# A change to a kernel

A Trainium2 kernel in Tile. Each change is traced through the code before it is run; then its result is given, and at the end why.

## The inputs

From the reference program:

~~~python
D_MODEL = 1024
BATCH = 1
SEQ = 512
DEPTH = 1
CHUNK = 64
N_META = 16
DC = D_MODEL
CONF_K = 31
DN_HEADS = 8
DN_DK = 128
DN_DV = 128
DN_CONV_K = 4
D_FF = 2816
FFN_CONV_K = 3
N_BRANCH = 2
EPS = 1e-6
HK = DN_HEADS * DN_DK
HV = DN_HEADS * DN_DV
D_IN = 2 * DC + 2 * HK + 2 * HV + 2 * DN_HEADS + N_BRANCH * D_MODEL
kernel_name = 'hybrid_conformer_gdn_convffn_block'
_drawn_inputs = setup_inputs
def setup_inputs(seed: int = 0) -> dict:
    key = jax.random.key(seed)
    ks = jax.random.split(key, 24)
    f32 = jnp.float32
    def nrm(k, shape, scale):
        return scale * jax.random.normal(k, shape, f32)
    dt = jnp.exp(jax.random.uniform(ks[11], (DEPTH, DN_HEADS), f32, math.log(1e-3), math.log(1e-1)))
    return {
        'x': nrm(ks[0], (BATCH, SEQ, D_MODEL), 1.0),
        'meta_tokens': nrm(ks[1], (N_META, D_MODEL), 1.0),
        'norm_mix_w': 1.0 + nrm(ks[2], (DEPTH, D_MODEL), 0.02),
        'w_in': nrm(ks[3], (DEPTH, D_MODEL, D_IN), D_MODEL ** -0.5),
        'b_gate': nrm(ks[4], (DEPTH, N_BRANCH * D_MODEL), 0.1),
        'conf_dw_w': nrm(ks[5], (DEPTH, CONF_K, DC), CONF_K ** -0.5),
        'conf_dw_b': nrm(ks[6], (DEPTH, DC), 0.02),
        'conf_ln_w': 1.0 + nrm(ks[7], (DEPTH, DC), 0.02),
        'conf_ln_b': nrm(ks[8], (DEPTH, DC), 0.02),
        'w_conf_out': nrm(ks[9], (DEPTH, DC, D_MODEL), DC ** -0.5),
        'dn_conv_w': nrm(ks[10], (DEPTH, DN_CONV_K, 2 * HK + HV), DN_CONV_K ** -0.5),
        'dn_A_log': jnp.log(jax.random.uniform(ks[12], (DEPTH, DN_HEADS), f32, 1.0, 16.0)),
        'dn_dt_bias': dt + jnp.log(-jnp.expm1(-dt)),
        'dn_norm_w': 1.0 + nrm(ks[13], (DEPTH, DN_DV), 0.02),
        'w_dn_out': nrm(ks[14], (DEPTH, HV, D_MODEL), HV ** -0.5),
        'w_out': nrm(ks[15], (DEPTH, D_MODEL, D_MODEL), D_MODEL ** -0.5),
        'norm_ffn_w': 1.0 + nrm(ks[16], (DEPTH, D_MODEL), 0.02),
        'w_up': nrm(ks[17], (DEPTH, D_MODEL, 2 * D_FF), D_MODEL ** -0.5),
        'ffn_dw_w': nrm(ks[18], (DEPTH, FFN_CONV_K, 2 * D_FF), FFN_CONV_K ** -0.5),
        'ffn_dw_b': nrm(ks[19], (DEPTH, 2 * D_FF), 0.02),
        'w_down': nrm(ks[20], (DEPTH, D_FF, D_MODEL), D_FF ** -0.5),
        'norm_final_w': 1.0 + nrm(ks[21], (D_MODEL,), 0.02),
    }
def setup_inputs(seed=0):
    import zlib
    import numpy as np
    out = dict(_drawn_inputs(seed))
    spreads = {}
    factors = {'norm_mix_w': 4.151,
     'b_gate': 3.171,
     'conf_dw_b': 27.336,
     'conf_ln_w': 57.832,
     'conf_ln_b': 64.0,
     'dn_norm_w': 8.0,
     'norm_ffn_w': 13.556,
     'ffn_dw_b': 13.377,
     'norm_final_w': 7.534}
    for name, (base, spread) in spreads.items():
        noise = np.random.default_rng([zlib.crc32(name.encode()), seed]).standard_normal(out[name].shape)
        drawn = base * np.exp(spread * noise) if base else spread * noise
        out[name] = __import__('jax').numpy.asarray(drawn.astype(out[name].dtype))
    for name, factor in factors.items():
        out[name] = (out[name] * factor).astype(out[name].dtype)
    return out
~~~

## The kernel

This version passes the check below. Parts that the changes do not touch are left out, as marked.

~~~python
import heapq
from contextlib import ExitStack, contextmanager
import numpy as np
import concourse.bacc as bacc
import concourse.bass as bass
import concourse.tile as tile
from concourse import mybir
from concourse.bass_utils import run_bass_kernel_spmd
F32 = mybir.dt.float32
F32R = mybir.dt.float32r
AF = mybir.ActivationFunctionType
ALU = mybir.AluOpType
AX = mybir.AxisListType
PSUM = bass.MemoryType.PSUM
DRAM = bass.MemoryType.DRAM
P = 128
D = 1024
KT = D // P
META = 16
SEQ = 512
T = META + SEQ
H = 8
CH = 128
NC = SEQ // CH
KCONF = 31
DFF = 2816
FT = DFF // P
EPS = 1e-6
PAD = 4
T0 = 12
TW = T - T0
HW = TW // 2
ROW = T + PAD
_COLS = [('mix', 8), ('cw', 8 * KCONF), ('cb', 8), ('lw', 8), ('lb', 8), ('dw', 24 * 4), ('bg', 16),
         ('nf', 8), ('fw', 2 * FT * 3), ('fb', 2 * FT), ('nl', 8), ('dn', 1), ('al', 8), ('dt', 8)]
COL = {}
# ... lines 37 to 40 left out
NPAR = _o
C_ID, C_TRI, C_MASK, C_ONE, C_SEL, C_EPS = 0, 128, 256, 384, 512, 1024
C_EPSDN = C_EPS + 1
NCST = C_EPS + 2
class Tl:
    def __init__(self, plan, space, tag, shape, dt, name, bufs=None):
        self.plan, self.space, self.tag, self.shape, self.dt, self.name = plan, space, tag, shape, dt, name
        self.row = int(np.prod(shape[1:]))
        self.hist, self.ops, self.real, self.left = [], 0, None, 0
class Vw:
    def __init__(self, tl, ap, path=()):
        self.tl, self.ap, self.path = tl, ap, path
    def _go(self, name, *a, **k):
        return Vw(self.tl, getattr(self.ap, name)(*a, **k), self.path + ((name, a, k),))
    def __getitem__(self, key):
        return self._go("__getitem__", key)
    def rearrange(self, *a, **k):
        return self._go("rearrange", *a, **k)
    def unsqueeze(self, *a):
        return self._go("unsqueeze", *a)
    def broadcast_to(self, *a):
        return self._go("broadcast_to", *a)
    def bitcast(self, dt):
        return Vw(self.tl, self.ap, self.path + (("bitcast", (dt,), {}),))
    @property
    def shape(self):
        return self.ap.shape
    @property
    def n(self):
        return int(np.prod(self.ap.shape[1:]))
    def box(self):
        dims, off, row = list(self.ap.ap), self.ap.offset, self.tl.row
        if self.tl.space == "dram":
            return (0, 1, off, off + sum((n - 1) * s for s, n in dims) + 1)
        p0, f0 = divmod(off, row)
        pn = dims[0][1] if dims[0][0] == row else 1
        rest = dims[1:] if dims[0][0] == row else dims
        return (p0, p0 + pn, f0, f0 + sum((n - 1) * s for s, n in rest) + 1)
    def make(self):
        r = self.tl.plan.real(self.tl)
        for name, a, k in self.path:
            r = getattr(r, name)(*a, **k)
        return r
class Op:
    _fields = ("eng", "fn", "a", "k", "prio", "deps", "succ", "late", "wait", "cost", "ready", "end", "tiles", "lat", "table")
class Rec:
    def __init__(self, plan, eng):
        self.plan, self.eng = plan, eng
    def __getattr__(self, fn):
        return lambda *a, **k: self.plan.add(self.eng, fn, a, k)
TABLES = {'Exp': ('exp',), 'Tanh': ('exp', 'silu'), 'Silu': ('silu',), 'Sqrt': ('sqrt',)}
AHEAD = {'PE': 3000, 'DVE': 3000, 'ACT': 3000, 'POOL': 400, 'SP': 400}
LAT = {'PE': 190, 'DVE': 200, 'ACT': 210, 'POOL': 250, 'SP': 60}
SAME = {'PE': 0, 'DVE': 62, 'ACT': 110, 'POOL': 100, 'SP': 0}
def hit(a, b):
    return a[0] < b[1] and b[0] < a[1] and a[2] < b[3] and b[2] < a[3]
def covers(a, b):
    return a[0] <= b[0] and a[1] >= b[1] and a[2] <= b[2] and a[3] >= b[3]
class Plan:
    def __init__(self, slots):
        self.stand = bacc.Bacc("TRN2", target_bir_lowering=False, num_devices=1)
        self.ops, self.prio, self.slots, self.count, self.late = [], 0, slots, 0, False
    def tile(self, space, tag, shape, dt=F32, name="t"):
        t = Tl(self, space, tag, list(shape), dt, name)
        self.count += 1
        return Vw(t, self.stand.dram_tensor(f"s{self.count}", tuple(shape), F32).ap())
    @contextmanager
    def at(self, by):
        self.prio, self.late = self.prio + by, True
        yield
        self.prio, self.late = self.prio - by, False
    def add(self, eng, fn, a, k):
        o = Op()
        o.eng, o.fn, o.a, o.k, o.prio, o.late = eng, fn, a, k, self.prio, self.late
        self.prio += 1
        i = len(self.ops)
        writes = [v for n, v in k.items() if n in ("out", "accum_out") and isinstance(v, Vw)]
        args = [v for v in list(a) + list(k.values()) if isinstance(v, Vw)]
        if "out" not in k:
            writes.append(a[0])
        reads = [v for v in args if not any(v is w for w in writes)]
        deps, o.tiles = set(), []
        for v in args:
            if v.tl not in o.tiles:
                o.tiles.append(v.tl)
                v.tl.left += 1
        for vs, w in ((reads, False), (writes, True)):
            for v in vs:
                b, h = v.box(), v.tl.hist
                for bb, j, ww in h:
                    if (w or ww) and j != i and hit(b, bb):
                        deps.add(j)
                if w:
                    h[:] = [x for x in h if x[1] == i or not covers(b, x[0])]
                h.append((b, i, w))
        o.deps, o.succ, o.table = deps, [], None
        o.cost, o.lat = self.price(eng, fn, a, k, writes[0])
        if eng == "ACT" and fn == "activation":
            o.table = TABLES.get(str(k["func"]).split(".")[-1])
        self.ops.append(o)
    def price(self, eng, fn, a, k, out):
        n = out.n
        if eng == "PE":
# ... lines 144 to 147 left out
            if lhs.tl.dt == F32R:
                return n / 2.4 + 0.5, 0
            big = lhs.shape[0] > 64 or lhs.n > 64
            return (max(4 * n / 2.4, 428 if n < 96 else 213) if big else max(1.667 * n, 53)), 0
        if fn == "dma_start":
            return 60, 2100 + n * min(out.shape[0], P) * 4 / 300.0
        aps = sum(isinstance(k.get(x), Vw) for x in ("scalar", "scalar1", "scalar2", "scale", "bias", "mul"))
        src = [v for x, v in k.items() if x.startswith("in") and isinstance(v, Vw)]
        psum = any(v.tl.space == "psum" for v in src + [out])
# ... lines 157 to 162 left out
    def order(self):
# ... lines 164 to 176 left out
        for i, o in enumerate(ops):
            if not o.wait:
                later[o.eng].append((0.0, o.prio, i))
        for e in engs:
            heapq.heapify(later[e])
        out = []
        while len(out) < len(ops):
            best = None
            for e in engs:
# ... lines 186 to 227 left out
                if pick is not None:
                    heapq.heappush(ready[e], pick[1:])
                    if best is None or pick[0] < best[0]:
                        best = (pick[0], e, pick[2], pick[1])
            if best is None:
                left = [i for i, o in enumerate(ops) if not hasattr(o, "end")]
                live = {}
                for v in tend:
                    if v.left and v.tag in slots:
                        live.setdefault(v.tag, []).append(v.name)
                raise RuntimeError(f"no slot left at {len(out)} of {len(ops)}, {max(free.values())}: { {g: (len(slots[g]), sorted(n)) for g, n in live.items()} }; next {[(ops[i].eng, ops[i].fn, [v.name for v in ops[i].tiles], ops[i].wait) for i in left if not ops[i].wait][:12]}")
            t, e, i, p = best
            ready[e].remove((p, i))
# ... lines 241 to 252 left out
            done[i] = 1
            while low < len(ops) and (done[low] or ops[low].late):
                low += 1
            for v in o.tiles:
# ... lines 257 to 262 left out
            for j in o.succ:
                s = ops[j]
                s.ready = max(s.ready, o.end + (SAME[e] if s.eng == e else LAT[e]))
                s.wait -= 1
                if not s.wait:
                    heapq.heappush(later[s.eng], (s.ready, s.prio, j))
        self.total = max(o.end for o in ops)
        return out
    def real(self, t):
        if t.real is None:
            t.real = self.maker(t)
        return t.real
    def emit(self, tc, maker, engines):
        self.maker = maker
        with tc.manual_schedule():
            for i in self.order():
                o = self.ops[i]
                get = lambda v: v.make() if isinstance(v, Vw) else v
                getattr(engines[o.eng], o.fn)(*(get(x) for x in o.a), **{n: get(x) for n, x in o.k.items()})
def program(tc, A, out):
    plan = Plan(SLOTS)
    V, S, G, PE, SY = (Rec(plan, e) for e in ("DVE", "ACT", "POOL", "PE", "SP"))
    def ext(ap):
        t = Tl(plan, "dram", None, list(ap.shape), F32, "ext")
        t.real = ap
        return Vw(t, ap)
    A = {n: ext(ap) for n, ap in A.items()}
    out = ext(out)
    def con(shape, name, space="sb"):
        return plan.tile(space, "con", shape, F32, name)
    def bt(dt=F32, n="bt"):
        return plan.tile("sb", "bt", [P, ROW], dt, n)
    def st(n="st", p=P, w=P):
        return plan.tile("sb", "st", [p, w], F32, n)
    def p2(n="p2"):
        return plan.tile("psum", "p2", [P, 2, 512], F32, n)
    def p1(n="p1"):
        return plan.tile("psum", "p1", [P, 512], F32, n)
    cst = con([P, NCST], "cst")
    par = con([P, NPAR], "par")
    ident = cst[:, C_ID:C_ID + P]
    tri = cst[:, C_TRI:C_TRI + P]
    maskm = cst[:, C_MASK:C_MASK + P]
    ones = cst[:, C_ONE:C_ONE + P]
    sel = [cst[:, C_SEL + g * P:C_SEL + (g + 1) * P] for g in range(4)]
    eps = cst[:, C_EPS:C_EPS + 1]
    epsdn = cst[:, C_EPSDN:C_EPSDN + 1]
    def pc(name, i=0, w=1):
        return par[:, COL[name] + i:COL[name] + i + w]
    def weights(src, n=D):
        w = plan.tile("sb", "wr", [P, D], F32, "wr")
        SY.dma_start(out=w[:, :n], in_=src)
        hi = plan.tile("sb", "wh", [P, D], F32R, "wh")
        lo = plan.tile("sb", "wl", [P, D], F32R, "wl")
        S.copy(out=hi[:, :n], in_=w[:, :n])
        V.tensor_tensor(out=lo[:, :n], in0=w[:, :n], in1=hi.bitcast(F32)[:, :n], op=ALU.subtract)
        return hi, lo
    def gemm(acc, ws, ah, al, ranges, k0=0, kn=None, first=True, last=True):
        wh, wl = ws
        kn = KT if kn is None else kn
        for k in range(kn):
            for j, (w, a) in enumerate(((wh, ah), (wh, al), (wl, ah))):
                for b, (c0, c1) in enumerate(ranges):
                    PE.matmul(acc[:, b, :c1 - c0], lhsT=w[:, k * P:(k + 1) * P], rhs=a[k0 + k][:, c0:c1],
                              start=first and k == 0 and j == 0, stop=last and k == kn - 1 and j == 2)
    def split(src, width, n="x"):
        hi, lo = bt(F32R, n + "h"), bt(F32R, n + "l")
        S.copy(out=hi[:, :width], in_=src)
        V.tensor_tensor(out=lo[:, :width], in0=src, in1=hi.bitcast(F32)[:, :width], op=ALU.subtract)
        return hi, lo
    def tree(ts, width):
        while len(ts) > 1:
            nx = []
            for i in range(0, len(ts), 2):
                t = bt(n="tr")
                V.tensor_tensor(out=t[:, :width], in0=ts[i][:, :width], in1=ts[i + 1][:, :width], op=ALU.add)
                nx.append(t)
            ts = nx
        return ts[0]
    def rstd_rows(s, width, scale, bias):
        q = width // 4
        acc = p1("rs")
        for g in range(4):
            PE.matmul(acc[32 * g:32 * g + 32, :q], lhsT=ones[:, :32], rhs=s[:, g * q:(g + 1) * q], start=True, stop=True)
        r = plan.tile("sb", "rr", [P, 132], F32, "rr")
        S.activation(out=r[:, :q], in_=acc[:, :q], func=AF.Sqrt, bias=bias, scale=scale)
        V.reciprocal(out=r[:, :q], in_=r[:, :q])
        return r
    def rstd_bc(s, width, scale, bias):
        q = width // 4
        r = rstd_rows(s, width, scale, bias)
        acc = p2("rb")
        for g in range(4):
            PE.matmul(acc[:, g // 2, (g % 2) * q:(g % 2 + 1) * q], lhsT=sel[g], rhs=r[:, :q], start=True, stop=True)
        return acc
    def rstd_sb(s, width, scale, bias, n):
        q = width // 4
        r = rstd_rows(s, width, scale, bias)
        t = bt(n=n)
        for b in range(2):
            acc = p1("rc")
            for g in range(2):
                PE.matmul(acc[:, g * q:(g + 1) * q], lhsT=sel[2 * b + g], rhs=r[:, :q], start=True, stop=True)
            S.copy(out=t[:, 2 * b * q:2 * (b + 1) * q], in_=acc[:, :2 * q])
        return t
    def halves(ap, w):
        return ap.rearrange("p (b w) -> p b w", b=2)
    xs, sq = [], []
    for k in range(KT):
        x = bt(n="x")
        SY.dma_start(out=x[:, :T], in_=A['xT'][k])
        xs.append(x)
    SY.dma_start(out=par, in_=A['par'])
    SY.dma_start(out=cst, in_=A['cst'])
    for k in range(KT):
        s = bt(n="sq")
        S.activation(out=s[:, :T], in_=xs[k][:, :T], func=AF.Square)
        sq.append(s)
    rb = rstd_bc(tree(sq, T), T, 1.0 / D, eps)
    uh, ul = [], []
    for k in range(KT):
        u = bt(n="u")
        V.scalar_tensor_tensor(out=halves(u[:, :T], 264), in0=halves(xs[k][:, :T], 264), scalar=pc('mix', k),
                               in1=rb[:, :, :264], op0=ALU.mult, op1=ALU.mult)
        hi, lo = bt(F32R, "uh"), bt(F32R, "ul")
        V.tensor_scalar(out=hi[:, :PAD], in0=cst[:, C_TRI + P - PAD:C_TRI + P], scalar1=0.0, scalar2=None, op0=ALU.mult)
        V.tensor_scalar(out=lo[:, :PAD], in0=cst[:, C_TRI + P - PAD:C_TRI + P], scalar1=0.0, scalar2=None, op0=ALU.mult)
        S.copy(out=hi[:, PAD:], in_=u[:, :T])
        V.tensor_tensor(out=lo[:, PAD:], in0=u[:, :T], in1=hi.bitcast(F32)[:, PAD:], op=ALU.subtract)
        uh.append(hi)
        ul.append(lo)
    V.tensor_scalar(out=pc('cw', 0, 8 * KCONF), in0=pc('cw', 0, 8 * KCONF), scalar1=0.5, scalar2=None, op0=ALU.mult)
    V.tensor_scalar(out=pc('bg', 0, 16), in0=pc('bg', 0, 16), scalar1=0.5, scalar2=None, op0=ALU.mult)
    FULL = ((PAD, PAD + 264), (PAD + 264, PAD + 528))
    HALO = ((0, 268), (264, 532))
    LATE = ((PAD + T0, PAD + T0 + HW), (PAD + T0 + HW, PAD + T))
    MIDR = ((0, HW), (HW, TW))
# ... lines 400 to 402 left out
    S.copy(out=halves(abT[:16, :T], 264), in_=acc[:16, :, :264])
# ... lines 404 to 409 left out
    V.tensor_copy(out=ab[:, :4], in_=abp[:, :64].rearrange("p (n c) -> p n c", c=16))
    V.tensor_copy(out=ab[:META, 4], in_=abp[:META, 64:80])
    def tiny(n):
        return con([P, 5, 8], n)
    a_, m_, e_, s_, s2, po = (tiny(f"g{i}") for i in range(6))
    dtb = pc('dt', 0, 8).unsqueeze(1).broadcast_to([P, 5, 8])
    V.tensor_tensor(out=a_, in0=ab[:, :, 0:8], in1=dtb, op=ALU.add)
    V.tensor_scalar(out=m_, in0=a_, scalar1=0.0, scalar2=None, op0=ALU.max)
    V.scalar_tensor_tensor(out=e_, in0=a_, scalar=-1.0, in1=a_, op0=ALU.mult, op1=ALU.max)
    S.activation(out=e_, in_=e_, func=AF.Exp, scale=-1.0)
    V.tensor_scalar(out=s_, in0=e_, scalar1=2.0, scalar2=None, op0=ALU.add)
    V.reciprocal(out=s_, in_=s_)
    V.tensor_tensor(out=s_, in0=s_, in1=e_, op=ALU.mult)
    V.tensor_tensor(out=s2, in0=s_, in1=s_, op=ALU.mult)
    V.tensor_scalar(out=po, in0=s2, scalar1=1.0 / 19.0, scalar2=None, op0=ALU.mult)
    for d in (17, 15, 13, 11, 9, 7, 5, 3):
        V.scalar_tensor_tensor(out=po, in0=po, scalar=1.0 / d, in1=s2, op0=ALU.add, op1=ALU.mult)
    V.scalar_tensor_tensor(out=po, in0=po, scalar=1.0, in1=s_, op0=ALU.add, op1=ALU.mult)
    V.scalar_tensor_tensor(out=po, in0=po, scalar=2.0, in1=m_, op0=ALU.mult, op1=ALU.add)
    ea = con([P, 8], "ea")
    S.activation(out=ea, in_=pc('al', 0, 8), func=AF.Exp)
    g_ = tiny("g_")
    V.scalar_tensor_tensor(out=g_, in0=po, scalar=-1.0, in1=ea.unsqueeze(1).broadcast_to([P, 5, 8]), op0=ALU.mult, op1=ALU.mult)
    be, bn = tiny("be"), tiny("bn")
    b_ = ab[:, :, 8:16]
    V.tensor_scalar(out=bn, in0=b_, scalar1=0.0, scalar2=None, op0=ALU.min)
    V.scalar_tensor_tensor(out=be, in0=b_, scalar=-1.0, in1=b_, op0=ALU.mult, op1=ALU.max)
    S.activation(out=bn, in_=bn, func=AF.Exp)
    S.activation(out=be, in_=be, func=AF.Exp, scale=-1.0)
    V.tensor_scalar(out=be, in0=be, scalar1=1.0, scalar2=None, op0=ALU.add)
    V.reciprocal(out=be, in_=be)
    V.tensor_tensor(out=be, in0=be, in1=bn, op=ALU.mult)
# ... lines 442 to 454 left out
    V.tensor_copy(out=f5(gc), in_=gp[:, 0:40])
    ngc = tiny("ngc")
    V.tensor_scalar(out=ngc, in0=gc, scalar1=-1.0, scalar2=None, op0=ALU.mult)
    S.activation(out=f5(egn), in_=gp[:, 0:40], func=AF.Exp)
    V.tensor_scalar(out=f5(egn), in0=f5(egn), scalar1=-1.0, scalar2=None, op0=ALU.mult)
    V.tensor_tensor(out=f5(egd)[:, :32], in0=gl[:, 0:32], in1=f5(gc)[:, :32], op=ALU.subtract)
    V.tensor_tensor(out=f5(egd)[:, 32:], in0=glm[:, 0:8], in1=f5(gc)[:, 32:], op=ALU.subtract)
    V.tensor_scalar(out=egd, in0=egd, scalar1=0.0, scalar2=None, op0=ALU.min)
    S.activation(out=egd, in_=egd, func=AF.Exp)
    S.activation(out=f5(cd)[:, :32], in_=gl[:, 0:32], func=AF.Exp)
    S.activation(out=f5(cd)[:, 32:], in_=glm[:, 0:8], func=AF.Exp)
    rows, erow = st("rows", 32), st("erow", 32)
    rowm, erom = st("rowm", 8, META), st("erom", 8, META)
    V.tensor_copy(out=rows, in_=gr[:32, 0:P])
    V.tensor_copy(out=rowm, in_=grm[:8, 0:META])
    S.activation(out=erow, in_=gr[:32, 0:P], func=AF.Exp)
    S.activation(out=erom, in_=grm[:8, 0:META], func=AF.Exp)
# ... lines 472 to 474 left out
    SY.dma_start(out=d_g, in_=rows)
    SY.dma_start(out=d_gm, in_=rowm)
    for n in range(NC):
        SY.dma_start(out=d_e[:, META + n * CH:META + (n + 1) * CH], in_=erow[n * 8:(n + 1) * 8])
    SY.dma_start(out=d_e[:, :META], in_=erom)
    d_gv = d_g.rearrange("(n h) i -> h n i", h=H)
    Em = con([META, H, META], "Em")
    SY.dma_start(out=Em, in_=d_gm.unsqueeze(0).broadcast_to([META, H, META]))
    for h in range(H):
        V.scalar_tensor_tensor(out=Em[:, h], in0=Em[:, h], scalar=gc[:META, 4, h:h + 1], in1=maskm[:META, :META],
                               op0=ALU.subtract, op1=ALU.min)
    S.activation(out=Em, in_=Em, func=AF.Exp)
    def conv4(acc, t, func=AF.Silu, out=None):
        c = bt(n="cv")
        cv = halves(c[:, :T], 264)
        S.mul(out=cv, in_=acc[:, :, 4:268], mul=pc('dw', t * 4 + 3))
        for j in (2, 1, 0):
            V.scalar_tensor_tensor(out=cv, in0=acc[:, :, 1 + j:265 + j], scalar=pc('dw', t * 4 + j), in1=cv,
                                   op0=ALU.mult, op1=ALU.add)
        S.activation(out=c[:, :T], in_=c[:, :T], func=func)
        return c
# ... lines 496 to 498 left out
    Mn = []
# ... lines 500 to 503 left out
    def keys(h):
        acc = p2("k")
        gemm(acc, weights(A['win'][24 + h]), uh, ul, HALO)
        kT.append(conv4(acc, 8 + h))
    def decays(h):
        e = bt(n="E")
        ev = e[:, :NC * CH].rearrange("p (n i) -> p n i", n=NC)
        SY.dma_start(out=ev, in_=d_gv[h].unsqueeze(0).broadcast_to([P, NC, CH]))
        G.affine_select(out=ev, in_=ev, pattern=[[0, NC], [1, CH]], base=0, channel_multiplier=-1,
                        compare_op=ALU.is_ge, fill=-1e30)
        for n in range(NC):
            S.activation(out=ev[:, n], in_=ev[:, n], func=AF.Exp, bias=ngc[:, n, h:h + 1])
        E.append(ev)
    def grams(h):
# ... lines 518 to 522 left out
        PE.transpose(tm[:META, :P], kt[:, :META], ident)
        junk = st("junk")
        for n in range(NC):
            S.activation(out=junk, in_=tp[:, n * P:(n + 1) * P], func=AF.Square, accum_out=ss[:, n, h:h + 1])
        S.activation(out=junk[:META], in_=tm[:META, :P], func=AF.Square, accum_out=ss[:META, 4, h:h + 1])
        k_ = bt(n="kd")
        kv = k_[:, :NC * P].rearrange("p (n d) -> p n d", n=NC)
        for n in range(NC):
            S.mul(out=kv[:, n], in_=tp[:, n * P:(n + 1) * P], mul=egd[:, n, h:h + 1])
        kd.append(kv)
        if h % 4 == 0:
            kdm_t.append(bt(n="kdm"))
        kmv = kdm_t[-1][:META, (h % 4) * P:(h % 4 + 1) * P]
        S.mul(out=kmv, in_=tm[:META, :P], mul=egd[:META, 4, h:h + 1])
        kdm.append(kmv)
        V.tensor_scalar(out=ss[:, :, h:h + 1], in0=ss[:, :, h:h + 1], scalar1=EPS, scalar2=None, op0=ALU.add)
        V.reciprocal(out=bb[:, :, h:h + 1], in_=ss[:, :, h:h + 1])
        V.tensor_tensor(out=bb[:, :, h:h + 1], in0=bb[:, :, h:h + 1], in1=be[:, :, h:h + 1], op=ALU.mult)
        V.tensor_scalar(out=nb[:, :, h:h + 1], in0=bb[:, :, h:h + 1], scalar1=-1.0, scalar2=None, op0=ALU.mult)
# ... lines 542 to 547 left out
        mn = bt(n="mn")[:, :NC * CH].rearrange("p (n i) -> p n i", n=NC)
        Mn.append(mn)
        for n in range(NC):
            V.scalar_tensor_tensor(out=mn[:, n], in0=gg[:, n * CH:(n + 1) * CH], scalar=nb[:, n, h:h + 1],
                                   in1=E[h][:, n], op0=ALU.mult, op1=ALU.mult)
        V.scalar_tensor_tensor(out=Mm[:, h], in0=gm[:META, :META], scalar=nb[:META, 4, h:h + 1],
                               in1=Em[:, h], op0=ALU.mult, op1=ALU.mult)
        for b in range(4):
            SY.dma_start(out=d_m[b, h].rearrange("n j t -> j n t"), in_=mn[32 * b:32 * b + 32, :, 32 * b:32 * b + 32])
    ivt = {}
    def inverses():
        SY.dma_start(out=d_mm.rearrange("h j t -> j h t"), in_=Mm)
        S.activation(out=sk, in_=ss, func=AF.Sqrt)
        MB = plan.tile("sb", "iv", [P, 32, 32], F32, "MB")
        XT = plan.tile("sb", "iv", [P, 32, 32], F32, "XT")
        pr = plan.tile("sb", "iv", [P, 32, 32], F32, "pr")
        SY.dma_start(out=MB.rearrange("p j t -> p (j t)"), in_=d_m.rearrange("b h n j t -> (b h n) (j t)"))
        V.memset(XT, 0.0)
        V.memset(XT.rearrange("p a b -> p (a b)")[:, 0:1024:33], 1.0)
        MBm, XTm, prm = (con([H, META, META], f"iv{i}") for i in range(3))
        SY.dma_start(out=MBm, in_=d_mm)
        V.memset(XTm, 0.0)
        V.memset(XTm.rearrange("p a b -> p (a b)")[:, 0:256:17], 1.0)
        def steps(M, X, w, n, c0, c1):
            pn = M.shape[0]
            for t in range(c1 - 1, 0, -1):
                c = max(c0, t)
                V.tensor_tensor(out=w[:, :t, c:c1], in0=M[:, :t, t].unsqueeze(2).broadcast_to([pn, t, c1 - c]),
                                in1=X[:, t, c:c1].unsqueeze(1).broadcast_to([pn, t, c1 - c]), op=ALU.mult)
                yield
                V.tensor_tensor(out=X[:, :t, c:c1], in0=X[:, :t, c:c1], in1=w[:, :t, c:c1], op=ALU.add)
                yield
        chains = [steps(MB, XT, pr, 32, 16, 32), steps(MB, XT, pr, 32, 0, 16), steps(MBm, XTm, prm, META, 0, META)]
        while chains:
            for c in list(chains[:2]):
                if next(c, 1) == 1:
                    chains.remove(c)
        d_x = con([4, 32, 32, 32], "d_x", "dram")
        d_xm = con([H, META, META], "d_xm", "dram")
        SY.dma_start(out=d_x.rearrange("b q c t -> (b q) (c t)"), in_=XT.rearrange("p c t -> p (c t)"))
        SY.dma_start(out=d_xm, in_=XTm)
        DL = plan.tile("sb", "iv", [P, 32, 32], F32, "DL")
        DU = plan.tile("sb", "iv", [P, 32, 32], F32, "DU")
        for b in range(4):
            SY.dma_start(out=DU[32 * b:32 * b + 32], in_=d_x[b].rearrange("q i c -> i q c"))
        V.transpose(out=DL.rearrange("p q t -> p (q t)"), in_=DU.rearrange("p q t -> p (q t)"))
        Tm = con([META, H, META], "Tm")
        SY.dma_start(out=Tm, in_=d_xm.rearrange("h i c -> i h c"))
        ivt.update(DL=DL, DU=DU, Tm=Tm)
    def grow(h):
        DL, DU = ivt['DL'], ivt['DU']
        M8 = Mn[h]
        L8, U8 = DL[:, NC * h:NC * h + NC], DU[:, NC * h:NC * h + NC]
        a = p1("gP")
        for q in range(NC):
            c = slice(q * 32, (q + 1) * 32)
            PE.matmul(a[32:64, c], lhsT=M8[0:32, q, 32:64], rhs=L8[0:32, q], start=True, stop=True)
            PE.matmul(a[96:128, c], lhsT=M8[64:96, q, 96:128], rhs=L8[64:96, q], start=True, stop=True, tile_position=(64, 96))
        pp = st("gp")
        S.copy(out=pp[32:64], in_=a[32:64, :NC * 32])
        S.copy(out=pp[96:128], in_=a[96:128, :NC * 32])
        x = p1("gX")
        for q in range(NC):
            c = slice(q * 32, (q + 1) * 32)
            PE.matmul(x[0:32, c], lhsT=pp[32:64, c], rhs=U8[32:64, q], start=True, stop=True)
            PE.matmul(x[64:96, c], lhsT=pp[96:128, c], rhs=U8[96:128, q], start=True, stop=True, tile_position=(96, 64))
            PE.matmul(x[32:64, c], lhsT=U8[32:64, q], rhs=pp[32:64, c], start=True, stop=True)
        x8 = x[:, :NC * 32].rearrange("p (q i) -> p q i", q=NC)
        xl = bt(n="xl")
        XL = xl[:, :NC * 64].rearrange("p (q i) -> p q i", q=NC)
        G.memset(XL[0:32, :, 32:64], 0.0)
        G.tensor_copy(out=XL[0:32, :, 0:32], in_=L8[0:32])
        G.tensor_copy(out=XL[32:64, :, 32:64], in_=L8[32:64])
        S.copy(out=XL[32:64, :, 0:32], in_=x8[32:64])
        S.copy(out=M8[0:32, :, 32:64], in_=x8[0:32])
        S.copy(out=M8[64:96, :, 96:128], in_=x8[64:96])
        for b in range(4):
            r = slice(32 * b, 32 * b + 32)
            G.tensor_copy(out=M8[r, :, r], in_=U8[r])
        a = p1("gP2")
        for q in range(NC):
            PE.matmul(a[64:128, q * 64:(q + 1) * 64], lhsT=M8[0:64, q, 64:128], rhs=XL[0:64, q], start=True, stop=True)
        p64 = xl[:, NC * 64:NC * 128]
        S.copy(out=p64[64:128], in_=a[64:128, :NC * 64])
        x = p1("gX2")
        for q in range(NC):
            PE.matmul(x[0:64, q * 64:(q + 1) * 64], lhsT=p64[64:128, q * 64:(q + 1) * 64], rhs=M8[64:128, q, 64:128], start=True, stop=True)
        S.copy(out=M8[0:64, :, 64:128], in_=x[0:64, :NC * 64].rearrange("p (q i) -> p q i", q=NC))
    cacc, csum = [], []
    def glu(f):
        acc = p2("cg")
        gemm(acc, weights(A['win'][8 + f]), uh, ul, FULL)
        t = bt(n="ct")
        S.activation(out=halves(t[:, :T], 264), in_=acc[:, :, :264], func=AF.Tanh, scale=0.5)
        acc = p2("cv")
        gemm(acc, weights(A['win'][f]), uh, ul, FULL)
        c = bt(n="c")
        V.scalar_tensor_tensor(out=halves(c[:, :T], 264), in0=halves(t[:, :T], 264), scalar=1.0, in1=acc[:, :, :264],
                               op0=ALU.add, op1=ALU.mult)
        a = bt(n="ca")
        cacc.append(a)
        with plan.at(20000):
            V.tensor_scalar(out=a[:, :TW], in0=c[:, T0:T], scalar1=pc('cw', f * KCONF + KCONF - 1),
                                   scalar2=pc('cb', f), op0=ALU.mult, op1=ALU.add)
            for d in range(1, KCONF):
                t0 = max(T0, d)
                V.scalar_tensor_tensor(out=a[:, t0 - T0:TW], in0=c[:, t0 - d:T - d],
                                              scalar=pc('cw', f * KCONF + KCONF - 1 - d), in1=a[:, t0 - T0:TW],
                                              op0=ALU.mult, op1=ALU.add)
            if f == 1:
                csum.append(bt(n="csum"))
            if f:
                V.tensor_tensor(out=csum[0][:, :TW], in0=a[:, :TW], in1=(csum if f > 1 else cacc)[0][:, :TW], op=ALU.add)
    oh, ol = [], []
    d_r = con([H, T], "d_r", "dram")
    st_h, st_r = {}, []
    def heads(h):
# ... lines 665 to 670 left out
        eg = bt(n="eg")
        SY.dma_start(out=eg[:, :T], in_=d_e[h:h + 1].broadcast_to([P, T]))
        qk = p1("qk")
        for n in range(NC):
            c = slice(META + n * CH, META + (n + 1) * CH)
            PE.matmul(qk[:, n * CH:(n + 1) * CH], lhsT=kT[h][:, c], rhs=qT[:, c], start=True, stop=True)
        V.tensor_tensor(out=E[h], in0=qk.rearrange("p (n i) -> p n i", n=NC), in1=E[h], op=ALU.mult)
        qm = p1("qkm")
        PE.matmul(qm[:META, :META], lhsT=kT[h][:, :META], rhs=qT[:, :META], start=True, stop=True)
        V.tensor_tensor(out=Em[:, h], in0=qm[:META, :META], in1=Em[:, h], op=ALU.mult)
        q2 = bt(n="q2")
        S.activation(out=q2[:, T0:T], in_=qT[:, T0:T], func=AF.Square, scale=0.128)
        V.tensor_tensor(out=qT[:, :T], in0=qT[:, :T], in1=eg[:, :T], op=ALU.mult)
        vp = p1("vp")
# ... lines 685 to 690 left out
        for n in range(NC):
            S.mul(out=vv[:, n], in_=vp[:, n * P:(n + 1) * P], mul=sk[:, n, h:h + 1])
        v0 = st("v0")
        S.mul(out=v0[:META], in_=vm[:META, :P], mul=sk[:META, 4, h:h + 1])
        o = bt(n="o")
        w0p = p1("w0")
        PE.matmul(w0p[:META, :P], lhsT=ivt['Tm'][:, h], rhs=v0[:META], start=True, stop=True)
        w0 = st("w0")
        S.mul(out=w0[:META], in_=w0p[:META, :P], mul=bb[:META, 4, h:h + 1])
# ... lines 700 to 702 left out
        S.copy(out=s, in_=sp[:, :P])
        op = p1("o0")
        PE.matmul(op[:, :META], lhsT=w0[:META], rhs=Em[:, h], start=True, stop=True)
        S.copy(out=o[:, :META], in_=op[:, :META])
# ... lines 707 to 727 left out
        o2 = bt(n="o2")
        S.activation(out=o2[:, T0:T], in_=o[:, T0:T], func=AF.Square)
        V.tensor_tensor(out=o2[:, T0:T], in0=o2[:, T0:T], in1=q2[:, T0:T], op=ALU.add)
        q = TW // 4
        acc = p1("rs")
        for g in range(4):
            PE.matmul(acc[32 * g:32 * g + 32, :q], lhsT=ones[:, :32], rhs=o2[:, T0 + g * q:T0 + (g + 1) * q], start=True, stop=True)
        if h % 2 == 0:
            st_r.append(plan.tile("sb", "rp", [P, 2, 129], F32, "rp"))
        r = st_r[-1]
        S.copy(out=r[:, h % 2], in_=acc[:, :q])
        if h % 2:
            S.activation(out=r, in_=r, func=AF.Sqrt, bias=epsdn, scale=1.0 / P)
            V.reciprocal(out=r, in_=r)
            for g in range(4):
                SY.dma_start(out=d_r[h - 1:h + 1, g * 129:(g + 1) * 129], in_=r[32 * g:32 * g + 1])
        st_h[h] = o
    def outs(h):
        o = st_h.pop(h)
        rb = bt(n="orb")
        SY.dma_start(out=rb[:, :TW], in_=d_r[h:h + 1, :TW].broadcast_to([P, TW]))
        acc = p2("z")
        gemm(acc, weights(A['win'][40 + h]), uh, ul, LATE)
        z = bt(n="z")
        S.activation(out=halves(z[:, :TW], HW), in_=acc[:, :, :HW], func=AF.Silu)
        V.scalar_tensor_tensor(out=rb[:, :TW], in0=o[:, T0:T], scalar=pc('dn'), in1=rb[:, :TW], op0=ALU.mult, op1=ALU.mult)
        V.tensor_tensor(out=z[:, :TW], in0=z[:, :TW], in1=rb[:, :TW], op=ALU.mult)
        a, b = split(z[:, :TW], TW, "o")
        oh.append(a)
        ol.append(b)
# ... lines 758 to 765 left out
    for h in (H - 2, H - 1):
        decays(h)
        grams(h)
    with plan.at(800):
        inverses()
    for f in range(2, KT):
        glu(f)
        if f > 3:
# ... lines 774 to 776 left out
        heads(h)
        if h % 2 == 0 and h:
            outs(h - 2)
            outs(h - 1)
    outs(H - 2)
    outs(H - 1)
    def gate(i):
        acc = p2("ga")
        gemm(acc, weights(A['win'][48 + i]), uh, ul, LATE)
        t = bt(n="gt")
        S.activation(out=halves(t[:, :TW], HW), in_=acc[:, :, :HW], func=AF.Tanh, scale=0.5, bias=pc('bg', i))
        return t
    def gated(t, wsrc, ah, al):
        acc = p2("y")
        gemm(acc, weights(wsrc), ah, al, MIDR)
        V.scalar_tensor_tensor(out=halves(t[:, :TW], HW), in0=halves(t[:, :TW], HW), scalar=1.0, in1=acc[:, :, :HW],
                               op0=ALU.add, op1=ALU.mult)
        return t
    sm = csum[0]
    mean = bt(n="mean")
    for b in range(2):
        mb = p1("mean")
        PE.matmul(mb[:, :HW], lhsT=ones, rhs=sm[:, b * HW:(b + 1) * HW], start=True, stop=True)
        S.mul(out=mean[:, b * HW:(b + 1) * HW], in_=mb[:, :HW], mul=1.0 / D)
    sq = []
    for f in range(KT):
        V.tensor_tensor(out=cacc[f][:, :TW], in0=cacc[f][:, :TW], in1=mean[:, :TW], op=ALU.subtract)
        s = bt(n="sq")
        S.activation(out=s[:, :TW], in_=cacc[f][:, :TW], func=AF.Square)
        if f:
            V.tensor_tensor(out=s[:, :TW], in0=s[:, :TW], in1=sq[:, :TW], op=ALU.add)
        sq = s
    rl = rstd_sb(sq, TW, 1.0 / D, eps, "rl")
    chh, chl = [], []
    for f in range(KT):
        V.tensor_tensor(out=cacc[f][:, :TW], in0=cacc[f][:, :TW], in1=rl[:, :TW], op=ALU.mult)
        S.activation(out=cacc[f][:, :TW], in_=cacc[f][:, :TW], func=AF.Silu, scale=pc('lw', f), bias=pc('lb', f))
        a, b = split(cacc[f][:, :TW], TW, "c")
        chh.append(a)
        chl.append(b)
    ydn = [gated(gate(KT + f), A['wdn'][f], oh, ol) for f in range(KT)]
    gcf = [gate(f) for f in range(KT)]
    mh, ml = [], []
    for f in range(KT):
        y = gated(gcf[f], A['wco'][f], chh, chl)
        V.tensor_tensor(out=y[:, :TW], in0=y[:, :TW], in1=ydn[f][:, :TW], op=ALU.add)
        a, b = split(y[:, :TW], TW, "m")
        mh.append(a)
        ml.append(b)
    hs, hh, hl, sq = [], [], [], []
    for f in range(KT):
        x = bt(n="xr")
        SY.dma_start(out=x[:, :TW], in_=A['xT'][f][:, T0:T])
        acc = p2("wo")
        gemm(acc, weights(A['wo'][f]), mh, ml, MIDR)
        V.scalar_tensor_tensor(out=halves(x[:, :TW], HW), in0=acc[:, :, :HW], scalar=0.5, in1=halves(x[:, :TW], HW),
                               op0=ALU.mult, op1=ALU.add)
        hs.append(x)
        hi, lo = bt(F32R, "hh"), bt(F32R, "hl")
        S.mul(out=hi[:, :TW], in_=x[:, :TW], mul=pc('nf', f))
        V.scalar_tensor_tensor(out=lo[:, :TW], in0=x[:, :TW], scalar=pc('nf', f), in1=hi.bitcast(F32)[:, :TW],
                               op0=ALU.mult, op1=ALU.subtract)
        hh.append(hi)
        hl.append(lo)
        s = bt(n="hsq")
        S.activation(out=s[:, :TW], in_=x[:, :TW], func=AF.Square)
        if f:
            V.tensor_tensor(out=s[:, :TW], in0=s[:, :TW], in1=sq[:, :TW], op=ALU.add)
        sq = s
    r2v = []
    def second_norm():
        r2 = rstd_sb(sq, TW, 1.0 / D, eps, "r2")
        r2v.extend([r2[:, 2:2 + 258], r2[:, 258:516]])
    UPR = ((2, 260), (258, 516))
    def up(t):
# ... lines 852 to 860 left out
        yv = halves(y[:, :SEQ], 256)
        S.activation(out=yv, in_=uv[:, :, 2:258], func=AF.Identity, scale=pc('fw', t * 3 + 2), bias=pc('fb', t))
        for j in (1, 0):
            V.scalar_tensor_tensor(out=yv, in0=uv[:, :, j:256 + j], scalar=pc('fw', t * 3 + j), in1=yv,
                                   op0=ALU.mult, op1=ALU.add)
        return y
    fh, fl = [], []
    for t in range(FT):
        g = up(t)
        S.activation(out=g[:, :SEQ], in_=g[:, :SEQ], func=AF.Silu)
        v = up(FT + t)
        V.tensor_tensor(out=g[:, :SEQ], in0=g[:, :SEQ], in1=v[:, :SEQ], op=ALU.mult)
        a, b = split(g[:, :SEQ], SEQ, "f")
        fh.append(a)
        fl.append(b)
    sq = None
    for f in range(KT):
        acc = p2("dn")
        for i, (k0, kn) in enumerate(((0, 8), (8, 8), (16, 6))):
            gemm(acc, weights(A['wd'][f][:, k0 * P:(k0 + kn) * P], kn * P), fh, fl, ((0, SEQ),), k0, kn,
                 first=i == 0, last=i == 2)
        o = hs[f]
        V.tensor_tensor(out=o[:, 4:TW], in0=o[:, 4:TW], in1=acc[:, 0], op=ALU.add)
        s = bt(n="fsq")
        S.activation(out=s[:, :SEQ], in_=o[:, 4:TW], func=AF.Square)
        if f:
            V.tensor_tensor(out=s[:, :SEQ], in0=s[:, :SEQ], in1=sq[:, :SEQ], op=ALU.add)
        sq = s
    rb = rstd_bc(sq, SEQ, 1.0 / D, eps)
    for f in range(KT):
        V.scalar_tensor_tensor(out=halves(hs[f][:, 4:TW], 256), in0=halves(hs[f][:, 4:TW], 256), scalar=pc('nl', f),
                               in1=rb[:, :, :256], op0=ALU.mult, op1=ALU.mult)
        SY.dma_start(out=out[f], in_=hs[f][:, 4:TW])
    with ExitStack() as ctx:
        pool = lambda name, bufs, **k: ctx.enter_context(tc.tile_pool(name=name, bufs=bufs, **k))
        pools = {"sb": pool("sb", 1), "dram": pool("dr", 1, space=DRAM), "psum": pool("ps", 1, space=PSUM)}
        names = {}
        def maker(t):
            names[t.name] = names.get(t.name, 0) + 1
            nm = f"{t.name}_{names[t.name]}"
            if t.tag == "con":
                return pools[t.space].tile(t.shape, t.dt, tag=nm, bufs=1, name=nm)
            return pools[t.space].tile(t.shape, t.dt, tag=t.tag, bufs=SLOTS[t.tag], name=nm)
        nc = tc.nc
        plan.emit(tc, maker, {"DVE": nc.vector, "ACT": nc.scalar, "POOL": nc.gpsimd, "PE": nc.tensor, "SP": nc.sync})
    return plan
SLOTS = {"bt": 75, "st": 8, "rr": 2, "rp": 2, "wr": 3, "iv": 3, "wh": 2, "wl": 2, "p2": 2, "p1": 4}
BACC = dict(dynamic_dma_scratch_size=1024)
def _pack(w):
    k, n = w.shape
    return np.ascontiguousarray(w.reshape(k // P, P, n // P, P).transpose(2, 1, 0, 3)).reshape(n // P, P, k)
def _cols(v):
    return v.reshape(-1, P).T
def arrays(x, meta_tokens, norm_mix_w, w_in, b_gate, conf_dw_w, conf_dw_b, conf_ln_w, conf_ln_b, w_conf_out,
           dn_conv_w, dn_A_log, dn_dt_bias, dn_norm_w, w_dn_out, w_out, norm_ffn_w, w_up, ffn_dw_w, ffn_dw_b,
           w_down, norm_final_w):
    a = {}
    a['xT'] = np.ascontiguousarray(np.concatenate([meta_tokens, x[0]], 0).T).reshape(KT, P, T)
    w = w_in[0]
    a['win'] = _pack(np.concatenate([w[:, :6144], w[:, 6160:]], 1))
# ... lines 921 to 924 left out
    parts = {'mix': _cols(norm_mix_w[0]), 'cw': taps(conf_dw_w[0]), 'cb': _cols(conf_dw_b[0]),
             'lw': _cols(conf_ln_w[0]), 'lb': _cols(conf_ln_b[0]), 'dw': taps(dn_conv_w[0]), 'bg': _cols(b_gate[0]),
             'nf': _cols(norm_ffn_w[0]), 'fw': taps(ffn_dw_w[0]), 'fb': _cols(ffn_dw_b[0]),
             'nl': _cols(norm_final_w), 'dn': _cols(dn_norm_w[0]),
# ... lines 929 to 942 left out
def kernel(**inputs):
    a = arrays(**{n: np.asarray(v) for n, v in inputs.items()})
    nc = bacc.Bacc("TRN2", target_bir_lowering=False, num_devices=1, **BACC)
    A = {n: nc.dram_tensor(f"in_{n}", v.shape, mybir.dt.from_np(v.dtype), kind="ExternalInput").ap() for n, v in a.items()}
    out = nc.dram_tensor("out_y", (KT, P, SEQ), F32, kind="ExternalOutput").ap()
    with tile.TileContext(nc) as tc:
        program(tc, A, out)
    r = run_bass_kernel_spmd(nc, [{f"in_{n}": v for n, v in a.items()}], core_ids=[0])
    y = r.results[0]["out_y"]
    return np.ascontiguousarray(y.reshape(D, SEQ).T).reshape(1, SEQ, D)
~~~

## The check

Each version is built for the chip and then run in the instruction-level simulator with its race detector on. The run must end, and the outputs must be finite and agree with the reference within bounds. A version can fail by a data race, a semaphore race, a deadlock, NaN or inf, wrong values, a read of memory that it has not written, or a refusal by the build. The simulator fills memory that was never written with NaN and refuses most reads of bytes that still belong to an earlier tile. Tile gives a tile its slot at its first write; tiles of one tag take their slots in the order in which the code first writes them, while other ready work may be reordered; a deadlock over slots is found when the kernel is built.

## Change 1, to the kernel above

~~~diff
--- before.py
+++ after.py
@@ -89,6 +89,8 @@
     def __getattr__(self, fn):
         return lambda *a, **k: self.plan.add(self.eng, fn, a, k)
 TABLES = {'Exp': ('exp',), 'Tanh': ('exp', 'silu'), 'Silu': ('silu',), 'Sqrt': ('sqrt',)}
+LNP = 1000
+WP = 0
 AHEAD = {'PE': 3000, 'DVE': 3000, 'ACT': 3000, 'POOL': 400, 'SP': 400}
 LAT = {'PE': 190, 'DVE': 200, 'ACT': 210, 'POOL': 250, 'SP': 60}
 SAME = {'PE': 0, 'DVE': 62, 'ACT': 110, 'POOL': 100, 'SP': 0}
@@ -106,9 +108,10 @@
         return Vw(t, self.stand.dram_tensor(f"s{self.count}", tuple(shape), F32).ap())
     @contextmanager
     def at(self, by):
-        self.prio, self.late = self.prio + by, True
+        was = self.late
+        self.prio, self.late = self.prio + by, was or by > 0
         yield
-        self.prio, self.late = self.prio - by, False
+        self.prio, self.late = self.prio - by, was
     def add(self, eng, fn, a, k):
         o = Op()
         o.eng, o.fn, o.a, o.k, o.prio, o.late = eng, fn, a, k, self.prio, self.late
@@ -279,7 +282,7 @@
                 o = self.ops[i]
                 get = lambda v: v.make() if isinstance(v, Vw) else v
                 getattr(engines[o.eng], o.fn)(*(get(x) for x in o.a), **{n: get(x) for n, x in o.k.items()})
-def program(tc, A, out):
+def record(A, out):
     plan = Plan(SLOTS)
     V, S, G, PE, SY = (Rec(plan, e) for e in ("DVE", "ACT", "POOL", "PE", "SP"))
     def ext(ap):
@@ -314,8 +317,9 @@
         SY.dma_start(out=w[:, :n], in_=src)
         hi = plan.tile("sb", "wh", [P, D], F32R, "wh")
         lo = plan.tile("sb", "wl", [P, D], F32R, "wl")
-        S.copy(out=hi[:, :n], in_=w[:, :n])
-        V.tensor_tensor(out=lo[:, :n], in0=w[:, :n], in1=hi.bitcast(F32)[:, :n], op=ALU.subtract)
+        with plan.at(WP):
+            S.copy(out=hi[:, :n], in_=w[:, :n])
+            V.tensor_tensor(out=lo[:, :n], in0=w[:, :n], in1=hi.bitcast(F32)[:, :n], op=ALU.subtract)
         return hi, lo
     def gemm(acc, ws, ah, al, ranges, k0=0, kn=None, first=True, last=True):
         wh, wl = ws
@@ -590,14 +594,18 @@
         DU = plan.tile("sb", "iv", [P, 32, 32], F32, "DU")
         for b in range(4):
             SY.dma_start(out=DU[32 * b:32 * b + 32], in_=d_x[b].rearrange("q i c -> i q c"))
+        for h in range(H):
+            for b in range(4):
+                r = slice(32 * b, 32 * b + 32)
+                SY.dma_start(out=Mn[h][r, :, r], in_=d_x[b, NC * h:NC * h + NC].rearrange("q i c -> i q c"))
         V.transpose(out=DL.rearrange("p q t -> p (q t)"), in_=DU.rearrange("p q t -> p (q t)"))
         Tm = con([META, H, META], "Tm")
         SY.dma_start(out=Tm, in_=d_xm.rearrange("h i c -> i h c"))
         ivt.update(DL=DL, DU=DU, Tm=Tm)
     def grow(h):
-        DL, DU = ivt['DL'], ivt['DU']
+        DL = ivt['DL']
         M8 = Mn[h]
-        L8, U8 = DL[:, NC * h:NC * h + NC], DU[:, NC * h:NC * h + NC]
+        L8 = DL[:, NC * h:NC * h + NC]
         a = p1("gP")
         for q in range(NC):
             c = slice(q * 32, (q + 1) * 32)
@@ -609,25 +617,21 @@
         x = p1("gX")
         for q in range(NC):
             c = slice(q * 32, (q + 1) * 32)
-            PE.matmul(x[0:32, c], lhsT=pp[32:64, c], rhs=U8[32:64, q], start=True, stop=True)
-            PE.matmul(x[64:96, c], lhsT=pp[96:128, c], rhs=U8[96:128, q], start=True, stop=True, tile_position=(96, 64))
-            PE.matmul(x[32:64, c], lhsT=U8[32:64, q], rhs=pp[32:64, c], start=True, stop=True)
+            PE.matmul(x[0:32, c], lhsT=pp[32:64, c], rhs=M8[32:64, q, 32:64], start=True, stop=True)
+            PE.matmul(x[64:96, c], lhsT=pp[96:128, c], rhs=M8[96:128, q, 96:128], start=True, stop=True, tile_position=(96, 64))
+            PE.matmul(x[32:64, c], lhsT=M8[32:64, q, 32:64], rhs=pp[32:64, c], start=True, stop=True)
         x8 = x[:, :NC * 32].rearrange("p (q i) -> p q i", q=NC)
-        xl = bt(n="xl")
-        XL = xl[:, :NC * 64].rearrange("p (q i) -> p q i", q=NC)
-        G.memset(XL[0:32, :, 32:64], 0.0)
-        G.tensor_copy(out=XL[0:32, :, 0:32], in_=L8[0:32])
-        G.tensor_copy(out=XL[32:64, :, 32:64], in_=L8[32:64])
-        S.copy(out=XL[32:64, :, 0:32], in_=x8[32:64])
+        xt = st("xt")
+        S.copy(out=xt[32:64], in_=x[32:64, :NC * 32])
         S.copy(out=M8[0:32, :, 32:64], in_=x8[0:32])
         S.copy(out=M8[64:96, :, 96:128], in_=x8[64:96])
-        for b in range(4):
-            r = slice(32 * b, 32 * b + 32)
-            G.tensor_copy(out=M8[r, :, r], in_=U8[r])
         a = p1("gP2")
         for q in range(NC):
-            PE.matmul(a[64:128, q * 64:(q + 1) * 64], lhsT=M8[0:64, q, 64:128], rhs=XL[0:64, q], start=True, stop=True)
-        p64 = xl[:, NC * 64:NC * 128]
+            c0, c1 = slice(q * 64, q * 64 + 32), slice(q * 64 + 32, q * 64 + 64)
+            PE.matmul(a[64:128, c0], lhsT=M8[0:32, q, 64:128], rhs=L8[0:32, q], start=True, stop=False)
+            PE.matmul(a[64:128, c0], lhsT=M8[32:64, q, 64:128], rhs=xt[32:64, q * 32:(q + 1) * 32], start=False, stop=True)
+            PE.matmul(a[64:128, c1], lhsT=M8[32:64, q, 64:128], rhs=L8[32:64, q], start=True, stop=True)
+        p64 = bt(n="p64")[:, :NC * 64]
         S.copy(out=p64[64:128], in_=a[64:128, :NC * 64])
         x = p1("gX2")
         for q in range(NC):
@@ -792,28 +796,31 @@
         V.scalar_tensor_tensor(out=halves(t[:, :TW], HW), in0=halves(t[:, :TW], HW), scalar=1.0, in1=acc[:, :, :HW],
                                op0=ALU.add, op1=ALU.mult)
         return t
-    sm = csum[0]
-    mean = bt(n="mean")
-    for b in range(2):
-        mb = p1("mean")
-        PE.matmul(mb[:, :HW], lhsT=ones, rhs=sm[:, b * HW:(b + 1) * HW], start=True, stop=True)
-        S.mul(out=mean[:, b * HW:(b + 1) * HW], in_=mb[:, :HW], mul=1.0 / D)
-    sq = []
-    for f in range(KT):
-        V.tensor_tensor(out=cacc[f][:, :TW], in0=cacc[f][:, :TW], in1=mean[:, :TW], op=ALU.subtract)
-        s = bt(n="sq")
-        S.activation(out=s[:, :TW], in_=cacc[f][:, :TW], func=AF.Square)
-        if f:
-            V.tensor_tensor(out=s[:, :TW], in0=s[:, :TW], in1=sq[:, :TW], op=ALU.add)
-        sq = s
-    rl = rstd_sb(sq, TW, 1.0 / D, eps, "rl")
     chh, chl = [], []
-    for f in range(KT):
-        V.tensor_tensor(out=cacc[f][:, :TW], in0=cacc[f][:, :TW], in1=rl[:, :TW], op=ALU.mult)
-        S.activation(out=cacc[f][:, :TW], in_=cacc[f][:, :TW], func=AF.Silu, scale=pc('lw', f), bias=pc('lb', f))
-        a, b = split(cacc[f][:, :TW], TW, "c")
-        chh.append(a)
-        chl.append(b)
+    def layer_norm():
+        sm = csum[0]
+        mean = bt(n="mean")
+        for b in range(2):
+            mb = p1("mean")
+            PE.matmul(mb[:, :HW], lhsT=ones, rhs=sm[:, b * HW:(b + 1) * HW], start=True, stop=True)
+            S.mul(out=mean[:, b * HW:(b + 1) * HW], in_=mb[:, :HW], mul=1.0 / D)
+        sq = []
+        for f in range(KT):
+            V.tensor_tensor(out=cacc[f][:, :TW], in0=cacc[f][:, :TW], in1=mean[:, :TW], op=ALU.subtract)
+            s = bt(n="sq")
+            S.activation(out=s[:, :TW], in_=cacc[f][:, :TW], func=AF.Square)
+            if f:
+                V.tensor_tensor(out=s[:, :TW], in0=s[:, :TW], in1=sq[:, :TW], op=ALU.add)
+            sq = s
+        rl = rstd_sb(sq, TW, 1.0 / D, eps, "rl")
+        for f in range(KT):
+            V.tensor_tensor(out=cacc[f][:, :TW], in0=cacc[f][:, :TW], in1=rl[:, :TW], op=ALU.mult)
+            S.activation(out=cacc[f][:, :TW], in_=cacc[f][:, :TW], func=AF.Silu, scale=pc('lw', f), bias=pc('lb', f))
+            a, b = split(cacc[f][:, :TW], TW, "c")
+            chh.append(a)
+            chl.append(b)
+    with plan.at(LNP):
+        layer_norm()
     ydn = [gated(gate(KT + f), A['wdn'][f], oh, ol) for f in range(KT)]
     gcf = [gate(f) for f in range(KT)]
     mh, ml = [], []
@@ -891,6 +898,9 @@
         V.scalar_tensor_tensor(out=halves(hs[f][:, 4:TW], 256), in0=halves(hs[f][:, 4:TW], 256), scalar=pc('nl', f),
                                in1=rb[:, :, :256], op0=ALU.mult, op1=ALU.mult)
         SY.dma_start(out=out[f], in_=hs[f][:, 4:TW])
+    return plan
+def program(tc, A, out):
+    plan = record(A, out)
     with ExitStack() as ctx:
         pool = lambda name, bufs, **k: ctx.enter_context(tc.tile_pool(name=name, bufs=bufs, **k))
         pools = {"sb": pool("sb", 1), "dram": pool("dr", 1, space=DRAM), "psum": pool("ps", 1, space=PSUM)}
~~~

### Trace

1. The hunks, in order.
- `LNP = 1000`, `WP = 0`: two priority offsets.
- `at`: saves and restores `late`; sets it only for `by > 0`.
- `program` is split into `record` and `program`; the pools stay in `program`.
- `weights`: the hi/lo split (tags `wh`, `wl`) goes inside `plan.at(WP)`.
- `inverses`: 8 × 4 = 32 new SP DMAs from `d_x` into the diagonal blocks `Mn[h][r, :, r]` (tag `bt`).
- `grow`, first part: `U8` is replaced by `M8[32:64, q, 32:64]` and `M8[96:128, q, 96:128]` in the `gX` matmuls (tag `p1`).
- `grow`, second part: `xl`/`XL`, the GpSimd memset and copies go; new `xt` (tag `st`); `gP2` becomes three K=32 matmuls per q; `p64` gets its own `bt` tile.
- LayerNorm moves into `layer_norm()` under `plan.at(LNP)`.

2. `at` and `weights`. With `by = 0`, `prio` is unchanged and `late = was or False = was`. The ops carry the same fields as before. The printed calls of `at` (800, 20000, 1000) each start from `late = False` and restore it, and `layer_norm` calls no `weights`. Nothing moves here.

3. New DMAs: source and index. `d_m[b, h]` is laid out "(b h n)", so partition p of `XT` is b·32 + 4h + n. `d_x.rearrange("b q c t -> (b q) (c t)")` gives q = 4h + n. The old path wrote `DU[32b+i, q, c] = d_x[b, q, i, c]`, took `U8 = DU[:, 4h:4h+4]` and copied `U8[r]` into `M8[r, :, r]`. The new DMA writes `Mn[h][32b+i, n, 32b+c] = d_x[b, 4h+n, i, c]`. For h=0, b=0: q 0..3; h=3, b=2: q 12..15 into rows 64..95, columns 64..95; h=7, b=3: q 28..31. Shapes are [32, 4, 32] on both sides, last dim 32 contiguous fp32. Same values as the removed copies.

4. Is the old diagonal of `mn` overwritten before it is read? The reader is `SY.dma_start(out=d_m[b, h]..., in_=mn[32 * b:32 * b + 32, :, 32 * b:32 * b + 32])`. The chain is that DMA → `MB` load → `steps` → `XT` → `d_x` store → new DMA, all data dependences on tiles. `inverses()` is recorded after the last `grams(h)`, so `Mn` has 8 entries and the read precedes the write.

5. `gP` reads only `M8[0:32, q, 32:64]` and `M8[64:96, q, 96:128]`, off-diagonal blocks that the new DMAs do not touch. `gX` reads diagonal blocks 1 and 3, written by the DMAs of step 3 with b=1 and b=3. Their start partitions, 32 and 96, equal those of `U8[32:64]` and `U8[96:128]` and match `pp`. The later copies into `M8[0:32, :, 32:64]` and `M8[64:96, :, 96:128]` hit other blocks. Operands are SBUF fp32, outputs PSUM.

6. `xt`. `st("xt")` is [128, 128]; `S.copy(out=xt[32:64], in_=x[32:64, :NC * 32])` writes 32 × 128 from PSUM columns 0..127, written by `PE.matmul(x[32:64, c], ...)` for q = 0..3. The reader `xt[32:64, q * 32:(q + 1) * 32]` takes columns 0..31 up to 96..127 of those rows. All were written.

7. Arithmetic of `gP2`. Old: lhsT `M8[0:64, q, 64:128]` against `XL = [[L0, 0], [X, L1]]`. Columns 0..31 give M[0:32]ᵀ·L0 + M[32:64]ᵀ·X; columns 32..63 give M[32:64]ᵀ·L1. The three new matmuls form these terms, so the algebra holds.

8. Written-bits in bank `a`. The Trainium skill, PSUM — Partial Sum Buffer, states that a start matmul clears the bits of the whole bank on the quadrants it writes, and that matmuls start and complete in program order. Per q the record order is A (c0, start), B (c0, add), C (c1, start). `add` makes B depend on A (same box). C has box columns q·64+32..q·64+63 and depends on neither. Could `order()` place C, or the next q's A, between A and B? A reads `L8` and an `M8` box (rows 0..31, flat columns q·128+64..q·128+127). The write `M8[0:32, :, 32:64]` has bounding columns 32..447, which hits A's box for q = 0, 1, 2 (64..127, 192..255, 320..383) but not q = 3 (448..511). So A3 may be ready before the ScalarE copies, while B3 waits for `xt`. C needs only rows 32..63 of `M8` and `L8`, ready early too. A C or A emitted between A3 and B3 would clear the bits and B3 would overwrite. Whether that happens rests on `order`, whose deciding lines are left out; it is possible, not shown.

9. Row tiles in bank `a`. A has operands at partition 0 (`M8[0:32...]`, `L8[0:32, q]`): row tile 0. B and C have operands at partition 32: row tile 1. All write `a[64:128, ...]`, one `p1` tile, one bank, quadrants 2 and 3. The same skill page states that different row tiles may not access one bank at the same time, and that two TensorE writes from different row tiles of one tiling mode into one bank × quadrant raise the collision at four or more fp32 columns; here each has 32. The Trainium skill, TensorE: Matmul & The Clock Gate, states that matmuls on different row groups run concurrently, starting a few ns apart. So queue order does not keep A0 and B0 apart. Tile gives two TensorE instructions queue order only and puts no semaphore between them.

10. Does anything separate them? A0→B0 (same bytes, columns 0..31), C0→A1, A1→B1, up to A3→B3: each trip mixes the two row tiles. The B matmuls may wait on ScalarE, but such a wait is on the `xt` copy, not on completion of an A; no line makes a row-tile-1 write wait for a row-tile-0 write. The old `gP2` was one K=64 matmul per q, a single tile. The other mixed groups differ: `gP` writes quadrant 1 from row 0 and quadrant 3 from row 64; `gX` writes quadrants 0 and 1 from row 32 and quadrant 2 from row 96. Each quadrant there has one row tile. The new `gP2` is the first with two row tiles in one bank × quadrant, for every emitted order, from the first `grow`.

11. `p64 = bt(n="p64")[:, :NC * 64]` has 256 of 532 columns; rows 64..127 are written by `S.copy` and read by `gX2`. `p64` replaces `xl` one for one in `bt`; `xt` adds one short-lived `st` tile beside `pp`, of 8 slots. `DU` is now freed after the transpose, easing `iv`.

12. `layer_norm`: same instructions, priority +1000 and `late`. `chh`, `chl` are filled before `gated(gcf[f], ...)` is recorded. Delaying it holds `cacc` while `ydn` and `gcf` tiles (16) become live; the live `bt` count against 75 depends on `order` and cannot be formed. A "no slot left" stop is possible.

13. Weighing. The row-tile conflict of steps 9 and 10 is present on every schedule and is met in the first `grow`. The cleared bits of step 8 are possible only. A slot shortage at build (step 12) would come earlier but is unproven. The expected first failure is a PSUM bank conflict between unordered TensorE writes, reported as a race; a build check refusing the same pair is the less likely form.

Verdict before the run: it fails with a data race (chance of passing: 14 in 100).

### Result

The version failed with a data race.

~~~text
PsumBankConflict: PSUM bank conflict (core 0): PE WRITE(gP2_1_2823) and the earlier PE WRITE(gP2_1_2823) both use PSUM bank 1, partitions 64-95, and nothing orders them: the earlier instruction is PE instruction #1576 and engine PE is only synchronized with PE instructions through #1553. PSUM collision: two Tensor Engine matmuls from different row tiles (stationary operands at SBUF partitions 32 and 0, tiling mode 32x64) write the same PSUM bank quadrant (partitions 64-127 and 64-127) without ordering. The PE array runs different row tiles of one tiling mode concurrently; on trn2 this is NRT error 1004 (PSUM_COLLISION) at 4 or more fp32 columns per matmul and silently wrong sums at 1-2 columns.
Prior Instruction I-2828 :  PE Matmult out=[dt.float32@gP2_1_2823_set+32928:[[512, 64], [1, 32]]] in=[dt.float32@DL_1_2787_set+32832:[[1024, 32], [1, 32]], dt.float32@mn_1_697_set+17344:[[532, 32], [1, 64]]] start_tensor_calc=True stop_tensor_calc=True tile_size=(32, 64) tile_position=(32, 64) 
Current Instruction I-2829 :  PE Matmult out=[dt.float32@gP2_1_2823_set+32960:[[512, 64], [1, 32]]] in=[dt.float32@DL_1_2787_set+96:[[1024, 32], [1, 32]], dt.float32@mn_1_697_set+448:[[532, 32], [1, 64]]] start_tensor_calc=True stop_tensor_calc=False tile_size=(32, 64) tile_position=(0, 64) 
~~~

## Trying a fix

Step 9 found this fault: `gP2_1` mixes stationary partitions 32 and 0 in bank 1. By offsets, I-2828 is C at q=2 and I-2829 is A at q=3. The repair can supply one row tile; one K=64 product does, without another `p1` bank.

~~~diff
--- before.py
+++ after.py
@@ -622,15 +622,16 @@
             PE.matmul(x[32:64, c], lhsT=M8[32:64, q, 32:64], rhs=pp[32:64, c], start=True, stop=True)
         x8 = x[:, :NC * 32].rearrange("p (q i) -> p q i", q=NC)
-        xt = st("xt")
-        S.copy(out=xt[32:64], in_=x[32:64, :NC * 32])
+        xl = bt(n="xl")
+        XL = xl[:, :NC * 64].rearrange("p (q i) -> p q i", q=NC)
+        G.memset(XL[0:32, :, 32:64], 0.0)
+        G.tensor_copy(out=XL[0:32, :, 0:32], in_=L8[0:32])
+        G.tensor_copy(out=XL[32:64, :, 32:64], in_=L8[32:64])
+        S.copy(out=XL[32:64, :, 0:32], in_=x8[32:64])
         S.copy(out=M8[0:32, :, 32:64], in_=x8[0:32])
         S.copy(out=M8[64:96, :, 96:128], in_=x8[64:96])
         a = p1("gP2")
         for q in range(NC):
-            c0, c1 = slice(q * 64, q * 64 + 32), slice(q * 64 + 32, q * 64 + 64)
-            PE.matmul(a[64:128, c0], lhsT=M8[0:32, q, 64:128], rhs=L8[0:32, q], start=True, stop=False)
-            PE.matmul(a[64:128, c0], lhsT=M8[32:64, q, 64:128], rhs=xt[32:64, q * 32:(q + 1) * 32], start=False, stop=True)
-            PE.matmul(a[64:128, c1], lhsT=M8[32:64, q, 64:128], rhs=L8[32:64, q], start=True, stop=True)
-        p64 = bt(n="p64")[:, :NC * 64]
+            PE.matmul(a[64:128, q * 64:(q + 1) * 64], lhsT=M8[0:64, q, 64:128], rhs=XL[0:64, q], start=True, stop=True)
+        p64 = xl[:, NC * 64:NC * 128]
         S.copy(out=p64[64:128], in_=a[64:128, :NC * 64])
         x = p1("gX2")
~~~

Each `gP2` write now has K=64 from partition 0, so its bank has one row tile and no accumulation that another start can break. The diagonal DMAs and the absence of `U8` stay. `xl` holds 512 of 532 columns and replaces `p64` in `bt`; `p1` is unchanged. The left-out part of `order` may still place operations so that slots run short, or a second fault from the DMAs or `layer_norm` may show; both seem less likely than a pass. Chance of passing: 83 in 100.

The patched version passed the check.

The pass confirms that with one row tile per `gP2` bank the reported conflict is gone, and no second fault showed; the patched version was not run on a chip. The patch cures the fault and adds no ordering device. It gives up the removal of the `XL` memset and of the two GpSimd copies from `L8`; the diagonal DMAs stay. No hunk was tested alone. No other printed place needs mending.

## Why change 1 failed

The rule that decides the case is in the message and in the Trainium skill, PSUM — Partial Sum Buffer: TensorE writes from different row tiles of one tiling mode may not meet unordered in one bank × quadrant, disjoint columns included. Before the change, one K=64 matmul per q, with operands from partition 0, kept a single row tile there. On a chip the overlap would raise error 1004.

The trace in hindsight. The deciding steps 9 and 10 hold: two row tiles wrote `a[64:128, ...]` with queue order only. The first run settles part of steps 12 and 13: the build found slots and did not refuse the pair, and the patched version was built too. Steps 8 and 12 rested on the left-out lines of `order`. Whether the cleared bits of step 8 would have shown stays open, since the first run stopped at the conflict; the patched version lacks that risk, because each `gP2` matmul there has `start=True, stop=True`.

To carry over. When a change splits a matmul along K into pieces whose operands start at different partitions, list the row tile of every matmul that writes each PSUM bank × quadrant. Two row tiles of one tiling mode that write one bank × quadrant with nothing but queue order between them conflict even on disjoint columns, because queue order on TensorE does not separate them.
